# A change to a kernel

A Trainium2 kernel in Tile. Each change is traced through the code before it is run; then its result is given, and at the end why.

## The inputs

From the reference program:

~~~python
D_MODEL = 1024
BATCH = 1
SEQ = 1024
DEPTH = 1
ML_HEADS = 4
ML_DIM = 64
ML_WIDTH = ML_HEADS * ML_DIM
ML_CHUNK = 64
CONV_W = 4
DA_HEADS = 4
DA_QK_DIM = 32
DA_V_DIM = 2 * DA_QK_DIM
DA_WIDTH = DA_HEADS * DA_V_DIM
NSA_HEADS = 8
NSA_GROUPS = 2
NSA_REP = NSA_HEADS // NSA_GROUPS
NSA_DIM = 64
NSA_WIDTH = NSA_HEADS * NSA_DIM
NSA_KV = NSA_GROUPS * NSA_DIM
CMP_BLOCK = 32
CMP_STRIDE = 16
CMP_HIDDEN = 4 * NSA_DIM
SEL_BLOCK = 64
SEL_TOPK = 16
WINDOW = 512
Q_BLOCK = 128
D_MIX = ML_WIDTH + DA_WIDTH + NSA_WIDTH
D_FF = 4 * D_MODEL
EPS = 1e-6
FORCE_SCORE = 1e4
IN_SIZES = (ML_WIDTH, ML_WIDTH, ML_WIDTH, ML_WIDTH, ML_HEADS, ML_HEADS,
            2 * DA_HEADS * DA_QK_DIM, 2 * DA_HEADS * DA_QK_DIM, DA_WIDTH,
            NSA_WIDTH, NSA_KV, NSA_KV, NSA_KV, NSA_KV, NSA_KV, NSA_KV, 3 * NSA_HEADS)
IN_COLS = sum(IN_SIZES)
kernel_name = 'hybrid_mlstm_diffattn_nsa_block'
F32 = jnp.float32
_drawn_inputs = setup_inputs
def setup_inputs(seed: int = 0) -> dict:
    key = jax.random.key(seed)
    ks = jax.random.split(key, 18)
    def nrm(k, shape, scale):
        return jax.random.normal(k, shape, F32) * scale
    x = nrm(ks[0], (BATCH, SEQ, D_MODEL), 1.0)
    norm1 = 1.0 + nrm(ks[1], (DEPTH, D_MODEL), 0.02)
    w_in = nrm(ks[2], (DEPTH, D_MODEL, IN_COLS), D_MODEL ** -0.5)
    ml_conv = nrm(ks[3], (DEPTH, CONV_W, 2 * ML_WIDTH), CONV_W ** -0.5)
    ig_bias = nrm(ks[4], (DEPTH, ML_HEADS), 0.1)
    fg_bias = jnp.linspace(3.0, 6.0, ML_HEADS, dtype=F32)[None, :] + nrm(ks[5], (DEPTH, ML_HEADS), 0.01)
    ml_gate_bias = jnp.concatenate([ig_bias, fg_bias], axis=-1)
    ml_norm = 1.0 + nrm(ks[6], (DEPTH, ML_WIDTH), 0.02)
    da_lambda = nrm(ks[7], (DEPTH, 4, DA_QK_DIM), 0.1)
    da_norm = 1.0 + nrm(ks[8], (DEPTH, DA_WIDTH), 0.02)
    nsa_pe = nrm(ks[9], (DEPTH, 2, CMP_BLOCK, NSA_DIM), 0.1)
    nsa_w1 = nrm(ks[10], (DEPTH, 2, CMP_BLOCK * NSA_DIM, CMP_HIDDEN), (CMP_BLOCK * NSA_DIM) ** -0.5)
    nsa_w2 = nrm(ks[11], (DEPTH, 2, CMP_HIDDEN, NSA_DIM), CMP_HIDDEN ** -0.5)
    w_out = nrm(ks[12], (DEPTH, D_MIX, D_MODEL), D_MIX ** -0.5)
    norm2 = 1.0 + nrm(ks[13], (DEPTH, D_MODEL), 0.02)
    w_ff1 = nrm(ks[14], (DEPTH, D_MODEL, D_FF), D_MODEL ** -0.5)
    w_ff2 = nrm(ks[15], (DEPTH, D_FF, D_MODEL), D_FF ** -0.5)
    final_norm = 1.0 + nrm(ks[16], (D_MODEL,), 0.02)
    return {'x': x, 'norm1': norm1, 'w_in': w_in, 'ml_conv': ml_conv, 'ml_gate_bias': ml_gate_bias,
            'ml_norm': ml_norm, 'da_lambda': da_lambda, 'da_norm': da_norm, 'nsa_pe': nsa_pe,
            'nsa_w1': nsa_w1, 'nsa_w2': nsa_w2, 'w_out': w_out, 'norm2': norm2,
            'w_ff1': w_ff1, 'w_ff2': w_ff2, 'final_norm': final_norm}
def setup_inputs(seed=0):
    import zlib
    import numpy as np
    out = dict(_drawn_inputs(seed))
    spreads = {}
    factors = {'ml_norm': 83.631,
     'da_norm': 110.864,
     'nsa_pe': 38.638,
     'norm2': 12.252,
     'final_norm': 23.56,
     'nsa_w1': 3.465,
     'nsa_w2': 2.956}
    for name, (base, spread) in spreads.items():
        noise = np.random.default_rng([zlib.crc32(name.encode()), seed]).standard_normal(out[name].shape)
        drawn = base * np.exp(spread * noise) if base else spread * noise
        out[name] = jnp.asarray(drawn.astype(out[name].dtype))
    for name, factor in factors.items():
        out[name] = (out[name] * factor).astype(out[name].dtype)
    return out
~~~

## The kernel

This version passes the check below. Parts that the changes do not touch are left out, as marked.

~~~python
import math
from contextlib import ExitStack
import concourse.bass as bass
import concourse.tile as tile
from concourse import mybir
from concourse._compat import with_exitstack
F32 = mybir.dt.float32
F32R = mybir.dt.float32r
BF16 = mybir.dt.bfloat16
AF = mybir.ActivationFunctionType
ALU = mybir.AluOpType
AX = mybir.AxisListType
PSUM = bass.MemoryType.PSUM
P = 128
S = 1024
D = 1024
NT = S // P
KT = D // P
# ... lines 19 to 28 left out
def kernel_body(
    ctx: ExitStack,
    tc: tile.TileContext,
    x: bass.AP,
    norm1: bass.AP,
    w_in: bass.AP,
    ml_conv: bass.AP,
    ml_gate_bias: bass.AP,
    ml_norm: bass.AP,
    da_lambda: bass.AP,
    da_norm: bass.AP,
    nsa_pe: bass.AP,
    nsa_w1: bass.AP,
    nsa_w2: bass.AP,
    w_out: bass.AP,
    norm2: bass.AP,
    w_ff1: bass.AP,
    w_ff2: bass.AP,
    final_norm: bass.AP,
    out: bass.AP,
):
# ... lines 50 to 52 left out
    w_in_r = w_in[0].rearrange("(kt p) c -> p kt c", p=P)
    w_out_r = w_out[0].rearrange("(kt p) c -> p kt c", p=P)
    w1_r = w_ff1[0].rearrange("(kt p) c -> p kt c", p=P)
    w2_r = w_ff2[0].rearrange("(kt p) c -> p kt c", p=P)
    def rows_bc(src, n, off=0):
        return bass.AP(tensor=src.tensor, offset=src.offset + off, ap=[[0, P], [1, n]])
    const = ctx.enter_context(tc.tile_pool(name="const", bufs=1))
    sm = ctx.enter_context(tc.tile_pool(name="sm", bufs=3))
# ... lines 61 to 69 stand in the diff
    def unit(name, shape=(P, 1024), dt=F32):
        v = up.tile([P, UW], dt, tag="u", name=name)[:, 0:math.prod(shape[1:])]
        return v.rearrange("p (a b) -> p a b", a=shape[1]) if len(shape) == 3 else v
    groups = {}
    turns = {}
    def bank(name, shape=(P, 512), tag="d"):
        ids = groups[tag]
        turns[tag] = turns.get(tag, -1) + 1
        i = ids[turns[tag] % len(ids)]
        return mm.tile(list(shape), F32, tag=f"p{i}", name=name, bufs=1)
# ... lines 80 to 82 left out
    set_banks(d=range(7), pre=(7,))
    def merge(*streams):
# ... lines 85 to 87 left out
        while True:
            live = [i for i, (st, _) in enumerate(streams) if pos[i] < len(st)]
# ... lines 90 to 96 left out
    def merged(*streams):
        res = []
        def rec(c, fn):
            return c, (lambda: res.append((c, fn)))
        merge(*[([rec(c, fn) for c, fn in st], w) for st, w in streams])
        return res
    def small(name, n, dt=F32, p=P, bufs=None):
        return sm.tile([p, n], dt, tag=name, name=name, bufs=bufs)
    def hi_lo(src, hi, lo, scale=1.0, eng=nc.vector):
        nc.scalar.activation(hi, src, AF.Copy, scale=scale)
        if scale == 1.0:
            eng.tensor_tensor(lo, src, f32(hi), op=ALU.subtract)
        else:
            nc.vector.scalar_tensor_tensor(lo, src, scale, f32(hi), op0=ALU.mult, op1=ALU.subtract)
    ident = const.tile([P, P], F32, name="ident")
    nc.gpsimd.memset(ident, 0.0)
    nc.gpsimd.affine_select(out=ident, in_=ident, compare_op=ALU.not_equal, fill=1.0, base=0,
                            pattern=[[-1, P]], channel_multiplier=1)
    identb = const.tile([P, P], BF16, name="identb")
    nc.vector.tensor_copy(identb, ident)
    mhalf = const.tile([P, 32], F32, name="mhalf")
    nc.vector.memset(mhalf, -0.5)
    sg0 = const.tile([P, 1], F32, name="sg0")
    tc.keep_in_program_order(nc.scalar.activation(sg0, mhalf[:, 0:1], AF.Sigmoid))
    def rstd_of(name, ss, n, width):
        v = small(name + "_v", n)
        nc.vector.tensor_scalar(v, ss, 1.0 / width, EPS, op0=ALU.mult, op1=ALU.add)
        r = small(name + "_r", n)
        nc.gpsimd.tensor_tensor(r, v, mhalf[:, :n], op=ALU.pow)
        return r
    def norm_pre(name, xt, g_bc, t):
        junk = unit(f"{name}_j{t}")
        ss = small("n_ss", 1)
        nc.scalar.activation(junk, xt, AF.Square, accum_out=ss)
        r = rstd_of("n", ss, 1, D)
        nc.vector.scalar_tensor_tensor(junk, xt, r[:, 0:1], g_bc, op0=ALU.mult, op1=ALU.mult)
        return junk
    def norm_post(name, xs, dst_hi, dst_lo, t):
        h, tt = t // 4, t % 4
        for z in range(2):
            pt = bank(f"{name}_pt{t}_{z}", (P, 4, P))
            for k in range(4):
                kt = 4 * z + k
                nc.tensor.transpose(pt[:, k, :], xs[:, kt * P:(kt + 1) * P], ident)
            his, los = ([d[h][2 * z + u][:, :, tt * P:(tt + 1) * P] for u in range(2)] for d in (dst_hi, dst_lo))
            for u in range(2):
                nc.scalar.copy(his[u], pt[:, 2 * u:2 * u + 2, :])
            for u in range(2):
                nc.vector.tensor_tensor(los[u], pt[:, 2 * u:2 * u + 2, :], f32(his[u]), op=ALU.subtract)
    def T_tiles(name):
        return [[unit(f"{name}{h}_{q}", (P, 2, 512), F32R) for q in range(4)] for h in range(2)]
    hTh = T_tiles("hTh")
    hTl = T_tiles("hTl")
    g1 = unit("g1")
# ... lines 151 to 168 left out
    gns = const.tile([P, NT, 24], F32, name="gns")
    wstk = ExitStack()
    wT = wstk.enter_context(tc.tile_pool(name="wT", bufs=2))
# ... lines 172 to 178 left out
        st = {}
# ... lines 180 to 236 left out
        for _ in range(n):
# ... lines 238 to 256 left out
    def proj_T(name, c0, evac):
        st = {}
        def load():
            st["raw"] = wT.tile([P, KT, P], F32, tag="raw", name=f"{name}_raw", bufs=2)
# ... lines 261 to 277 left out
        for _, fn in tasks:
# ... lines 279 to 338 left out
    nc.vector.tensor_reduce(hm, ident[0:NR, 0:NR].rearrange("p (c h) -> p h c", h=4), axis=AX.X, op=ALU.add)
    par = mlp.tile([NR, 2, 64], F32, name="par", bufs=1)
    nc.vector.tensor_reduce(par[:, :, 0:1], ident[0:NR, 0:NR].rearrange("p (n a) -> p a n", a=2), axis=AX.X, op=ALU.add)
    nc.vector.tensor_copy(par[:, :, 1:64], par[:, :, 0:1].to_broadcast([NR, 2, 63]))
    msk = mlp.tile([NR, 2 * NT], F32, name="msk", bufs=1)
    nc.vector.tensor_reduce(msk, ident[0:NR, 0:NR].rearrange("p (n a) -> p n a", a=2), axis=AX.X, op=ALU.add)
# ... lines 345 to 371 left out
    def pre_gates():
        nc.vector.tensor_scalar(l_a, fpre, -1.0, None, op0=ALU.mult)
        nc.vector.tensor_tensor(l_a, l_a, fpre, op=ALU.min)
        nc.scalar.activation(l_a, l_a, AF.Exp)
        nc.scalar.activation(l_a, l_a, AF.Ln, bias=1.0)
        nc.vector.tensor_scalar(logf, fpre, 0.0, None, op0=ALU.min)
        nc.vector.tensor_tensor(logf, logf, l_a, op=ALU.subtract)
    def pre_cumsum():
        pb_ = bank("mlb", tag="pre")
# ... lines 381 to 383 left out
    def pre_rows():
        pr = bank("mlr", tag="pre")
        nc.tensor.transpose(pr[0:NR, 0:P], bu[:, 0].rearrange("p c h -> p (c h)"), ident)
        nc.tensor.transpose(pr[0:NR, P:2 * P], bu[:, 1].rearrange("p c h -> p (c h)"), ident)
        nc.vector.tensor_copy(bT, pr[0:NR, 0:P])
        nc.vector.tensor_copy(uT, pr[0:NR, P:2 * P])
        nc.vector.tensor_tensor_scan(cmx, zrow, uT, -3.0e38, ALU.add, ALU.max)
        nc.vector.tensor_copy(gl[:, 0:1], bT[:, P - 1:P])
        nc.vector.tensor_copy(gl[:, 1:2], cmx[:, P - 1:P])
    def pre_stab():
        p1 = bank("mlp1", tag="pre")
        nc.tensor.transpose(p1[0:1, 0:NR], gl[:, 0:1], ident[0:NR, 0:NR])
        nc.tensor.transpose(p1[0:1, NR:2 * NR], gl[:, 1:2], ident[0:NR, 0:NR])
        nc.vector.tensor_copy(g1r, p1[0:1, 0:2 * NR])
        for c in range(NT - 1):
            a, b = slice(4 * c, 4 * c + 4), slice(4 * c + 4, 4 * c + 8)
            nc.vector.tensor_tensor(mrd[:, b], mp[:, a], g1r[:, NR + 4 * c:NR + 4 * c + 4], op=ALU.max)
            nc.vector.tensor_tensor(mp[:, b], f32(mrd[:, b]), g1r[:, a], op=ALU.add)
    def pre_weights():
        p2 = bank("mlp2", tag="pre")
        nc.tensor.transpose(p2[0:NR, 0:1], mp, ident[0:1, 0:1])
        nc.vector.tensor_copy(mcol[:, 0:1], p2[0:NR, 0:1])
        nc.vector.tensor_scalar(cm, cmx, mcol[:, 0:1], None, op0=ALU.max)
        nc.vector.tensor_scalar(mcol[:, 1:2], cmf[:, P - 1:P], -1.0, None, op0=ALU.mult)
        for h in range(4):
            nc.vector.tensor_scalar(cmD[:, h % 2, h // 2, :], cmf, hm[:, h:h + 1], None, op0=ALU.mult)
        nc.scalar.activation(er, cmf, AF.Exp, bias=mcol[:, 0:1], scale=-1.0)
        nc.scalar.activation(uT, uT, AF.Exp, bias=mcol[:, 1:2])
        nc.vector.tensor_tensor(bT, bT, cmf, op=ALU.add)
        nc.scalar.activation(bT, bT, AF.Exp, scale=-1.0)
    def pre_cols():
        pcol = bank("mlcol", tag="pre")
        for i, rows in enumerate((er, uT, bT)):
            nc.tensor.transpose(pcol[:, i * NR:(i + 1) * NR], rows, ident[0:NR, 0:NR])
        nc.vector.tensor_copy(cols.rearrange("p a c h -> p (a c h)"), pcol[:, 0:3 * NR])
        nc.vector.tensor_scalar(cols[:, 1], cols[:, 1], 0.125, None, op0=ALU.mult)
# ... lines 420 to 428 stand in the diff
    def ml_a(c):
        ck = slice(c * P, (c + 1) * P)
        pa = [bank(f"mla{c}_{a}", (P, 4, P), "ma") for a in range(2)]
        for a in range(2):
            nc.tensor.matmul(pa[a][:, 2:4, :], selr[:, c:c + 1].to_broadcast([NR, P]), cmD[:, a], start=True, stop=True)
        for h in range(4):
            r = slice(64 * (h % 2), 64 * (h % 2) + 64)
            nc.tensor.matmul(pa[h % 2][:, h // 2, :], mlk[h // 2][r, ck], mlq[h // 2][r, ck], start=True, stop=True)
        Et = mlp.tile([P, 2, 2, P], F32, tag="E", name=f"E{c}", bufs=2)
        for h in range(4):
            nc.scalar.activation(Et[:, h % 2, h // 2, :], pa[h % 2][:, 2 + h // 2, :], AF.Exp,
                                 bias=u_t[:, c, h:h + 1], scale=-1.0)
# ... lines 441 to 443 left out
        for a in range(2):
            nc.vector.scalar_tensor_tensor(Wt[:, a], pa[a][:, 0:2, :], 0.125, Et[:, a], op0=ALU.mult, op1=ALU.mult)
        kw_ = None
        if c < NT - 1:
            pk = bank(f"mlkt{c}", tag="mk")
            for j in range(2):
                nc.tensor.transpose(pk[:, j * P:(j + 1) * P], mlk[j][:, ck], ident)
            kw_ = mlp.tile([P, 4, 64], F32, tag="kw", name=f"kw{c}", bufs=2)
            nc.vector.tensor_tensor(kw_, pk[:, 0:256].rearrange("p (h d) -> p h d", h=4),
                                    cols[:, 1, c, :, None].to_broadcast([P, 4, 64]), op=ALU.mult)
        ml_st[c] = Wt, kw_
    def ml_b(c):
        ck = slice(c * P, (c + 1) * P)
        Wt, kw_ = ml_st.pop(c)
        pn = [bank(f"mln{c}_{a}", tag="mn") for a in range(2)]
        if c < NT - 1:
            for h in range(4):
                r0 = 64 * (h % 2)
                o = 65 * (h // 2)
                nc.tensor.matmul(pn[1][r0:r0 + 64, o:o + 65], kw_[:, h, :], vaug[:, c, h, :], start=True, stop=True)
# ... lines 464 to 468 left out
        if c < NT - 1:
            Cn, Cp = Cst[c % 2], Cst[(c - 1) % 2]
            for j in range(2):
                for a in range(2):
                    rs, cs = slice(64 * a, 64 * a + 64), slice(65 * a, 65 * a + 65)
                    new = pn[1][rs, 65 * j:65 * j + 65]
                    if c == 0:
                        nc.vector.tensor_copy(Cn[rs, j, cs], new)
                    else:
                        nc.vector.scalar_tensor_tensor(Cn[rs, j, cs], Cp[rs, j, cs], slast[rs, c, j:j + 1], new,
                                                       op0=ALU.mult, op1=ALU.add)
        num = mlp.tile([P, 4, 65], F32, tag="num", name=f"num{c}", bufs=2)
        intra = pn[0][:, 0:260].rearrange("p (h d) -> p h d", h=4)
        if c > 0:
            for j in range(2):
                nc.vector.tensor_tensor(num[:, 2 * j:2 * j + 2, :], pn[j][:, 260:390].rearrange("p (a d) -> p a d", a=2),
                                        cols[:, 0, c, 2 * j:2 * j + 2, None].to_broadcast([P, 2, 65]), op=ALU.mult)
            nc.vector.tensor_tensor(num, num, intra, op=ALU.add)
        else:
            nc.vector.tensor_copy(num, intra)
        den = small("mlden", 4)
        nc.vector.scalar_tensor_tensor(den, num[:, :, 64], -1.0, num[:, :, 64], op0=ALU.mult, op1=ALU.max)
        nc.vector.tensor_tensor(den, den, cols[:, 2, c, :], op=ALU.max)
        nc.vector.reciprocal(den, den)
        y = mlp.tile([P, 256], F32, tag="y", name=f"mly{c}", bufs=2)
        nc.vector.tensor_tensor(y.rearrange("p (h d) -> p h d", h=4), num[:, :, 0:64],
                                den[:, :, None].to_broadcast([P, 4, 64]), op=ALU.mult)
# ... lines 496 to 502 stand in the diff
            ml_tasks.append((2.0, lambda c=c: ml_a(c + 1)))
        ml_tasks.append((2.2, lambda c=c: ml_b(c)))
    def proj_staged(nm, c0, dst, scale):
        d = {}
        def ev(h, pt):
            if h == 0:
                d["h"], d["l"] = unit(nm + "_sh", dt=F32R), unit(nm + "_sl", dt=F32R)
            hs = slice(512 * h, 512 * h + 512)
# ... lines 511 to 516 left out
    def proj_keys(br, c0):
        bi = "sw".index(br)
        def ev(h, pt):
            if h == 0:
                for g in range(2):
                    KH[br, g] = unit(f"KH{br}{g}", dt=F32R)
                    KL[br, g] = unit(f"KL{br}{g}", dt=F32R)
                    nc.vector.tensor_copy(KL[br, g][64:96, :], ident[64:96, 64 + bi:65 + bi].to_broadcast([32, S]))
            hs = slice(512 * h, 512 * h + 512)
            for g in range(2):
                r = slice(64 * g, 64 * g + 64)
                o = slice(64 - 64 * g, 128 - 64 * g)
                nc.scalar.copy(KH[br, g][r, hs], pt[r, :])
                nc.scalar.copy(KH[br, g][o, hs], pt[r, :])
# ... lines 531 to 533 left out
    def proj_cmp(nm, c0):
        def ev(h, pt):
            if h == 0:
                raws[nm] = [unit(f"{nm}T{g}") for g in range(2)]
            for g in range(2):
                dst = raws[nm][g]
                r = slice(64 * g, 64 * g + 64)
                eng = nc.scalar.copy if g == 0 else nc.vector.tensor_copy
                eng(dst[0:64, 512 * h:512 * h + 512], pt[r, :])
                if h == 0:
                    eng(dst[64:128, 0:511], pt[r, 1:512])
                else:
                    eng(dst[64:128, 511:1023], pt[r, :])
        return proj_T(nm, c0, ev)
    NCB = 63
    w2c = mlp.tile([P, 2, 2, 64], F32, name="w2c", bufs=1)
    pe2 = const.tile([P, 2, 16], F32, name="pe2")
    kcs_h = const.tile([P, 2, 64], F32R, name="kcs_h")
    kcs_l = const.tile([P, 2, 64], F32R, name="kcs_l")
    vcs = const.tile([P, 2, 2, 64], F32, name="vcs")
    def cmp_setup():
        nc.sync.dma_start(w2c, nsa_w2[0].rearrange("v (k p) d -> p v k d", p=P))
        pe_raw = unit("pe_raw")[0:32, 0:P]
        nc.sync.dma_start(pe_raw, nsa_pe[0].rearrange("v (a b) d -> (v a) (b d)", b=2))
        pe_ps = bank("pe_ps", tag="pre")
        nc.tensor.transpose(pe_ps[:, 0:32], pe_raw, ident[0:32, 0:32])
        nc.vector.tensor_copy(pe2.rearrange("p a b -> p (a b)"), pe_ps[:, 0:32])
        nc.gpsimd.memset(vcs, 0.0)
    def compress(v, nm):
        st = {}
        w1v = nsa_w1[0, v].rearrange("(a p) f -> p a f", p=P)
        def part(a4):
            if a4 == 0:
                st["pb"] = bank(f"cmp{nm}", tag="pre")
                st["w"] = []
                for i in range(2):
                    st["w"].append(unit(f"w1{nm}{i}", (P, 4, 256)))
                    nc.sync.dma_start(st["w"][i], w1v[:, 4 * i:4 * i + 4, :])
            elif a4 < 3:
                st["w"].append(unit(f"w1{nm}{a4 + 1}", (P, 4, 256)))
                nc.sync.dma_start(st["w"][a4 + 1], w1v[:, 4 * a4 + 4:4 * a4 + 8, :])
            pb, w1t = st["pb"], st["w"][a4]
            for aa in range(4):
                a = 4 * a4 + aa
                blk = mlp.tile([P, 2 * NCB], F32, tag="blk", name=f"blk{nm}{a}", bufs=3)
                for g in range(2):
                    src = raws[nm][g].rearrange("p (c s) -> p c s", s=16)
                    o = (2 * a) // 16
                    nc.vector.tensor_scalar(blk[:, g * NCB:(g + 1) * NCB], src[:, o:o + NCB, (2 * a) % 16],
                                            pe2[:, v, a:a + 1], None, op0=ALU.add)
                nc.tensor.matmul(pb[0:2 * NCB, 0:256], blk, w1t[:, aa, :], start=(a == 0), stop=(a == 15))
        def fin():
            pb = st["pb"]
            gl_ = unit(f"gelu{nm}")
            hid, hb, g_t = (gl_[0:2 * NCB, 256 * i:256 * i + 256] for i in range(3))
            nc.scalar.copy(hb, pb[0:2 * NCB, 0:256])
            nc.vector.tensor_tensor(g_t, hb, hb, op=ALU.mult)
            nc.vector.tensor_scalar(g_t, g_t, 0.044715, 1.0, op0=ALU.mult, op1=ALU.add)
            nc.vector.tensor_tensor(g_t, g_t, hb, op=ALU.mult)
            nc.scalar.activation(g_t, g_t, AF.Tanh, scale=math.sqrt(2.0 / math.pi))
            nc.vector.scalar_tensor_tensor(hb, g_t, 1.0, hb, op0=ALU.add, op1=ALU.mult)
            ph = bank(f"cmph{nm}", tag="pre")
            for m in range(2):
                nc.tensor.transpose(ph[:, m * 2 * NCB:(m + 1) * 2 * NCB], hb[:, m * P:(m + 1) * P],
                                    ident[0:2 * NCB, 0:2 * NCB])
            hid = gl_[:, 0:4 * NCB]
            kcf = gl_[:, 768:1024]
            nc.vector.tensor_copy(hid, ph[:, 0:4 * NCB])
            po = bank(f"cmpo{nm}", tag="pre")
            if v == 0:
                for m in range(2):
                    nc.tensor.matmul(po[0:64, 0:2 * NCB], w2c[:, 0, m, :], hid[:, m * 2 * NCB:(m + 1) * 2 * NCB],
# ... lines 606 to 608 left out
                nc.vector.tensor_scalar(kf[:, :, 0:NCB], po[0:64, 0:2 * NCB].rearrange("p (g c) -> p g c", g=2),
                                        0.5, None, op0=ALU.mult)
                for r in range(2):
                    rs = slice(64 * r, 64 * r + 64)
                    nc.vector.tensor_copy(kcs_h[rs], kf)
                    nc.vector.tensor_tensor(kcs_l[rs], kf, f32(kcs_h[0:64]), op=ALU.subtract)
            else:
                for g in range(2):
                    for m in range(2):
                        nc.tensor.matmul(po[0:NCB, g * 64:(g + 1) * 64],
                                         hid[:, m * 2 * NCB + g * NCB:m * 2 * NCB + (g + 1) * NCB],
                                         w2c[:, 1, m, :], start=(m == 0), stop=(m == 1))
                for r in range(2):
                    nc.vector.tensor_scalar(vcs[64 * r:64 * r + NCB, :, r, :], po[0:NCB, 0:P].rearrange("p (g d) -> p g d", g=2),
                                            0.5, None, op0=ALU.mult)
        return [(1.8, lambda a4=a4: part(a4)) for a4 in range(4)] + [(0.5, fin)]
    cmp_setup()
    das = {(n, j): proj_staged(f"da{n}{j}", c0 + P * j, lambda z, n=n, j=j: da_d["qk".index(n), j, z],
                               32.0 ** -0.5 if n == "q" else 1.0) for j in range(2) for n, c0 in (("q", C_DAQ), ("k", C_DAK))}
    nqs = [proj_staged(f"nq{j}", C_NSQ + P * j, lambda z, j=j: nq_d[z, j], 0.125) for j in range(4)]
    kds = [proj_keys("s", C_KS), proj_keys("w", C_KW)]
    gk, gv = proj_cmp("kc", C_KC), proj_cmp("vc", C_VC)
    fill = [gk, gv, das["q", 0], das["k", 0], das["q", 1], das["k", 1]]
    tk = ahead(fill + nqs + kds)
# ... lines 633 to 637 left out
    set_banks(d=(0, 1), ma=(2, 3), mn=(4, 5), mk=(6,), pre=(7,))
# ... lines 639 to 641 left out
    mdiag = const.tile([P, P], BF16, name="mdiag")
    nc.gpsimd.memset(mdiag, 0.0)
    nc.gpsimd.affine_select(out=mdiag, in_=mdiag, compare_op=ALU.is_ge, fill=NEG, base=0,
                            pattern=[[-1, P]], channel_multiplier=1)
    mtail = const.tile([P, P], BF16, name="mtail")
    nc.gpsimd.memset(mtail, 0.0)
    nc.gpsimd.affine_select(out=mtail, in_=mtail, compare_op=ALU.is_gt, fill=NEG, base=0,
                            pattern=[[1, P]], channel_multiplier=-1)
    mcmp = const.tile([P, NT, 64], BF16, name="mcmp")
# ... lines 651 to 658 stand in the diff
    nc.sync.dma_start(gda, rows_bc(da_norm, 256))
    nc.vector.tensor_scalar(gda, gda, 1.0 - LAM_INIT, None, op0=ALU.mult)
    def dtile(name, shape, tag, dt=F32):
        return wkd.tile(shape, dt, tag=tag, name=name, bufs={"big": 5, "hd": 3, "dq": 2}[tag])
    nlam = const.tile([P, 1], F32, name="nlam")
    def da_lam():
# ... lines 665 to 669 left out
        nc.vector.tensor_tensor(lp, l4[:, 0:4:2, :], l4[:, 1:4:2, :], op=ALU.mult)
        lam_s = small("lam_s", 2, bufs=1)
        nc.vector.tensor_reduce(lam_s, lp, axis=AX.X, op=ALU.add)
        nc.scalar.activation(lam_s, lam_s, AF.Exp)
        nc.vector.tensor_tensor(nlam, lam_s[:, 1:2], lam_s[:, 0:1], op=ALU.subtract)
        nc.vector.tensor_scalar(nlam, nlam, -LAM_INIT, None, op0=ALU.add)
    dk = {}
    def da_keys(j):
        for jj in range(4):
            K = unit(f"dK{j}{jj}", dt=F32R)
            for b in range(2):
                src = da_d[1, j, b, 32 * jj:32 * jj + 32, :]
                nc.sync.dma_start(f32(K[64 * b:64 * b + 64]), bass.AP(tensor=src.tensor, offset=src.offset,
                                                                     ap=[[0, 2], [S, 32], [1, S]]))
            dk[4 * j + jj] = K
    def da_query(j, qt, st):
        Q = dtile(f"dQ{j}_{qt}", [P, 4, P], "dq", F32R)
        for i in range(4):
            src = da_d[0, j, i % 2, :, qt * P:(qt + 1) * P]
            nc.sync.dma_start(f32(Q[32 * i:32 * i + 32]), bass.AP(tensor=src.tensor, offset=src.offset,
                                                                 ap=[[S, 32], [32 * S, 4], [1, P]]))
        st["Q"] = Q
    def da_score(j, qt, hh, st):
        kl = P * (qt + 1)
        if hh == 0:
            st["rden"] = small("da_rden", 2, bufs=4)
            st["att"] = []
        dens = small("da_den", 4, bufs=4)
        ps_ = []
        for m in range(2):
            mp_ = 4 * j + 2 * hh + m
            Q, K = st["Q"][:, 2 * hh + m, :], dk[mp_]
            nm = small("da_nm", 2, bufs=8)
            s_ = []
            for z, n0 in enumerate(range(0, kl, 512)):
                n1 = min(n0 + 512, kl)
                b = bank(f"das{mp_}_{qt}_{z}", tag="ds")
# ... lines 707 to 710 left out
                s_.append((b, n0, n1))
            if len(s_) == 2:
                nc.vector.tensor_tensor(nm[:, 0:1], nm[:, 0:1], nm[:, 1:2], op=ALU.min)
            p_ = dtile(f"dap{mp_}_{qt}", [P, S], "big")
            for z, (b, n0, n1) in enumerate(s_):
                nc.scalar.activation(p_[:, n0:n1], b[:, 0:n1 - n0], AF.Exp, bias=nm[:, 0:1],
                                     accum_out=dens[:, 2 * z + m:2 * z + m + 1])
            ps_.append(p_)
        if kl > 512:
            nc.vector.tensor_tensor(dens[:, 0:2], dens[:, 0:2], dens[:, 2:4], op=ALU.add)
        rden = st["rden"]
        nc.vector.reciprocal(rden[:, hh:hh + 1], dens[:, 0:1])
        cf = small("da_cf", 1, bufs=4)
        nc.vector.reciprocal(cf, dens[:, 1:2])
        nc.vector.scalar_tensor_tensor(cf, cf, dens[:, 0:1], nlam, op0=ALU.mult, op1=ALU.mult)
        nc.vector.scalar_tensor_tensor(ps_[0][:, :kl], ps_[1][:, :kl], cf[:, 0:1], ps_[0][:, :kl],
                                       op0=ALU.mult, op1=ALU.add)
        st["att"].append(ps_[0])
    def da_pv(j, qt, k0, st):
        n = min(4, qt + 1 - k0)
        if k0 == 0:
            st["po"] = bank(f"dao{j}_{qt}", tag="po")
        aT = []
        for hh in range(2):
            pt = bank(f"daT{j}_{qt}_{k0}_{hh}", tag="dt")
            for k in range(n):
                nc.tensor.transpose(pt[:, k * P:(k + 1) * P], st["att"][hh][:, (k0 + k) * P:(k0 + k + 1) * P], ident)
            a_ = dtile(f"daPT{j}_{qt}_{k0}_{hh}", [P, 512], "hd")
            nc.scalar.copy(a_[:, :n * P], pt[:, :n * P])
            aT.append(a_)
        for k in range(n):
            kt = k0 + k
            for hh in range(2):
                h = 2 * j + hh
                nc.tensor.matmul(st["po"][64 * hh:64 * hh + 64, 0:P], dav[kt // 4][:, kt % 4, h * 64:(h + 1) * 64],
                                 aT[hh][:, k * P:(k + 1) * P], start=(kt == 0), stop=(kt == qt))
    def da_fin(j, qt, st):
        po = st["po"]
        oT = dtile(f"daoT{j}_{qt}", [P, P], "hd")
        nc.scalar.copy(oT, po[:, 0:P])
        nc.tensor.transpose(po[:, P:2 * P], oT, ident)
        y = dtile(f"day{j}_{qt}", [P, 3, P], "hd")
# ... lines 753 to 759 stand in the diff
        prev = None
        for qt in range(NT):
            st = sts[qt]
            sc_t = [(0.12 * (qt + 1) + 0.2, lambda qt=qt, hh=hh, st=st: da_score(j, qt, hh, st)) for hh in range(2)]
            if qt + 1 < NT:
                sc_t.insert(0, (0.1, lambda qt=qt: da_query(j, qt + 1, sts[qt + 1])))
            tasks += sc_t if prev is None else merged((sc_t, 1.0), (prev, 1.0))
            prev = [(0.44 * min(4, qt + 1 - k0), lambda qt=qt, k0=k0, st=st: da_pv(j, qt, k0, st))
                    for k0 in range(0, qt + 1, 4)] + [(0.1, lambda qt=qt, st=st: da_fin(j, qt, st))]
        return tasks + prev
    x2 = {}
# ... lines 771 to 777 stand in the diff
    def wo_part(part, t):
        if part == 0:
# ... lines 780 to 789 stand in the diff
        else:
            m_ = [dtile(f"mT{z}{part}_{t}", [P, 4, P], "hd", F32R) for z in "hl"]
        hi_lo(pt, *m_)
        for n in range(2):
            ns_ = slice(512 * n, 512 * n + 512)
            po = bank(f"wo{part}_{t}_{n}", tag="d")
            i = 0
            for k in range(4):
                for a, b in ((0, 0), (1, 0), (0, 1)):
                    nc.tensor.matmul(po, m_[a][:, k, :], wo[4 * part + k][b][:, ns_], start=(i == 0), stop=(i == 11))
                    i += 1
            nc.vector.tensor_tensor(x2[t][:, ns_], x2[t][:, ns_], po, op=ALU.add)
    def wo_tasks(part, ts):
        return [(4.0, lambda t=t: wo_part(part, t)) for t in ts]
    def wo_loads(part):
        return [(0.5, lambda k=k: wo_load(4 * part + k)) for k in range(4)]
    set_banks(d=(0, 1), ds=(2, 3, 4, 5), dt=(6,), po=(7,))
# ... lines 807 to 815 left out
    def ntile(name, shape, tag):
        return wkn.tile(shape, F32, tag=tag, name=name, bufs={"pt": 3, "acc": 4, "hc": 3, "ot": 2, "y": 3}[tag])
# ... lines 818 to 820 left out
    def ns_q(qt):
        st = ns_st[qt]
        st["y"] = ntile(f"yns{qt}", [P, 512], "y")
        QS = unit(f"QS{qt}", (P, 8, P), F32R)
        M2 = unit(f"M2{qt}", (P, 8, P), F32R)
        for dst, z in ((QS[0:64], 0), (QS[64:128], 1), (M2[0:64], 0)):
            src = nq_d[z, 0, :, qt * P:(qt + 1) * P]
            nc.sync.dma_start(f32(dst), bass.AP(tensor=src.tensor, offset=src.offset,
                                                ap=[[S, 64], [64 * S, 8], [1, P]]))
# ... lines 830 to 836 stand in the diff
            st["c"] = bank(f"nsc{qt}", tag="ch")
            nc.tensor.matmul(st["c"].rearrange("p (h c) -> p h c", h=8), identb,
                             mcmp[:, qt, None, :].to_broadcast([P, 8, 64]), start=True, stop=False)
        h, z = i // 2, i % 2
        nc.tensor.matmul(st["c"][:, h * 64:(h + 1) * 64], st["QS"][:, h, :], (kcs_h, kcs_l)[z][:, h // 4, :],
                         start=False, stop=(i == 15))
    def ns_cmp(qt):
        st = ns_st[qt]
        gt = gns[:, qt, :].rearrange("p (h b) -> p h b", b=3)
        sps = st["c"]
        nmc = small("nmc", 8)
        nc.vector.tensor_reduce(nmc, sps.rearrange("p (h c) -> p h c", h=8), axis=AX.X, op=ALU.max, negate=True)
        nc.vector.tensor_scalar(nmc, nmc, 1e29, None, op0=ALU.min)
        pc = ntile(f"pc{qt}", [P, 8, 64], "hc")
        dn = small("nsd", 8, bufs=2)
        for h in range(8):
            nc.scalar.activation(pc[:, h, :], sps[:, h * 64:(h + 1) * 64], AF.Exp, bias=nmc[:, h:h + 1],
                                 accum_out=dn[:, h:h + 1])
        nc.vector.tensor_scalar(dn, dn, 1e-30, None, op0=ALU.max)
        nc.vector.reciprocal(dn, dn)
        nc.vector.tensor_tensor(dn, dn, gt[:, :, 0], op=ALU.mult)
        nc.vector.tensor_tensor(pc, pc, dn[:, :, None].to_broadcast([P, 8, 64]), op=ALU.mult)
        pt = bank(f"nscT{qt}", tag="ch")
        for j in range(4):
            nc.tensor.transpose(pt[:, j * P:(j + 1) * P], pc[:, 2 * j:2 * j + 2, :].rearrange("p a c -> p (a c)"), ident)
# ... lines 862 to 870 stand in the diff
        return k0, qt + 1 - k0
    def ns_max(qt):
        st = ns_st[qt]
        tasks = []
        cs = [(0.1, lambda i=i: ns_cmp_score(qt, i)) for i in range(16)]
        for bi, br in enumerate(("s", "w")):
            k0, nk = ns_range(br, qt)
            kl = nk * P
            for pi, off in enumerate(range(0, kl, 512)):
                w = min(512, kl - off)
                nb = 512 // w
                def piece(h0, bi=bi, br=br, pi=pi, off=off, w=w, nb=nb, k0=k0, kl=kl):
                    hs = range(h0, min(8, h0 + nb))
                    mx_ = bank(f"nsm{br}{qt}_{off}_{h0}", tag="mx")
# ... lines 885 to 887 left out
                    if br == "w" and qt >= 4 and off == 0:
                        mk.append((0, mtail))
                    if off + w == kl:
                        mk.append((w - P, mdiag))
                    for i, h in enumerate(hs):
# ... lines 893 to 898 left out
                    for z, (c0, m) in enumerate(mk):
                        nc.tensor.matmul(m3[:, :, c0:c0 + P], identb, m[:, None, :].to_broadcast([P, n, P]),
                                         start=False, stop=(z == len(mk) - 1))
                    dst = (st["nm"] if pi == 0 else st["nm2"])[:, 8 * bi + h0:8 * bi + h0 + n]
                    nc.vector.tensor_reduce(dst, m3, axis=AX.X,
                                            op=ALU.max, negate=True)
                    if pi == 1 and h0 + n >= 8:
                        a = st["nm"][:, 8 * bi:8 * bi + 8]
                        nc.vector.tensor_tensor(a, a, st["nm2"][:, 8 * bi:8 * bi + 8], op=ALU.min)
                for h0 in range(0, 8, nb):
                    tasks.append((0.42 * w * min(nb, 8) / 1000.0 + 0.05, lambda h0=h0, f=piece: f(h0)))
        def rows():
            pt = bank(f"nsr{qt}", tag="rw")
            nc.tensor.transpose(pt[0:16, 0:P], st["nm"], ident)
            mr = small("ns_mr", P, F32R, 16, bufs=1)
            nc.vector.tensor_copy(mr, pt[0:16, 0:P])
            for bi in range(2):
                nc.sync.dma_start(f32(st["M2"][64 + bi:65 + bi, :, :]), f32(mr[8 * bi:8 * bi + 8, :]))
        tasks.append((0.15, rows))
        return [(0.05, lambda: ns_q(qt))] + tasks + [(CC + 0.05, lambda: (run(cs), ns_cmp(qt)))]
    def ns_attn(qt):
        st = ns_st[qt]
        units = [(bi, br, k) for bi, br in enumerate(("s", "w")) for k in range(ns_range(br, qt)[1])]
        tasks = []
        def score(bi, br, k):
            k0, nk = ns_range(br, qt)
            ks = slice((k0 + k) * P, (k0 + k + 1) * P)
            pT = ntile(f"nsp{br}{qt}_{k}", [P, 1024], "pt").rearrange("p (g c) -> p g c", g=2)
            for g in range(2):
                gs = slice(4 * g, 4 * g + 4)
                s_ = bank(f"nst{br}{qt}_{k}_{g}", tag="st")
                nc.tensor.matmul(s_, KL[br, g][0:66, ks], st["M2"][0:66, gs, :], start=True, stop=False)
                nc.tensor.matmul(s_, KH[br, g][:, ks], st["QS"][:, gs, :], start=False, stop=True)
                nc.scalar.activation(pT[:, g, :], s_, AF.Exp)
# ... lines 933 to 940 left out
        def pv_(bi, br, k):
            k0, nk = ns_range(br, qt)
            kt = k0 + k
            pT = st["p", br, k]
            if k == 0:
                st["o", br] = bank(f"nso{br}{qt}", tag="ot")
            for g in (1, 0):
                c0 = P * bi + 64 * g
                nc.tensor.matmul(st["o", br][64 * g:64 * g + 64, :], vsw[kt // 4][:, kt % 4, c0:c0 + 64], pT[:, g, :],
                                 start=(k == 0), stop=(k == nk - 1))
            if nk == 1:
                st["acc", br] = [pT[:, g, :] for g in range(2)]
            elif k == 1:
                acc = [ntile(f"acc{br}{qt}_{g}", [P, 512], "acc") for g in range(2)]
                nc.gpsimd.tensor_tensor(acc[0], st["p", br, 0][:, 0], pT[:, 0], op=ALU.add)
                nc.vector.tensor_tensor(acc[1], st["p", br, 0][:, 1], pT[:, 1], op=ALU.add)
                st["acc", br] = acc
            elif k > 1:
                acc = st["acc", br]
                nc.gpsimd.tensor_tensor(acc[0], acc[0], pT[:, 0], op=ALU.add)
                nc.vector.tensor_tensor(acc[1], acc[1], pT[:, 1], op=ALU.add)
            if k == nk - 1:
                oT = ntile(f"nsoT{br}{qt}", [P, 4, P], "ot")
                nc.scalar.copy(oT.rearrange("p r q -> p (r q)"), st["o", br])
                st["oT", br] = oT
        for i, u in enumerate(units):
            tasks.append((0.9, lambda u=u: score(*u)))
            if i > 0:
                tasks.append((1.1, lambda u=units[i - 1]: pv_(*u)))
        tasks.append((0.9, lambda u=units[-1]: pv_(*u)))
# ... lines 971 to 999 stand in the diff
    merge((da[-CUT:], 1.0), (wo_loads(0) + merged((ns_max(ORDER[0]), 1.0), (wo_tasks(0, T0), 1.0)), 1.0))
    set_banks(st=(0, 1), ot=(2,), ch=(3,), mt=(7,), rw=(3,), mx=(4, 5), d=(6, 7))
    F0 = (1, 2, 1, 2, 1, 0, 0, 0)
    F1 = (0, 0, 0, 0, 1, 1, 2, 2)
    FIN = 2
    FC = 256
    ff_first = []
    def ff_early(i):
        raw, hi, lo = (dtile(f"f1{z}0_{i}", [P, 4, FC], "big", F32 if z == "r" else F32R) for z in "rhl")
        nc.sync.dma_start(raw, w1_r[:, 4 * i:4 * i + 4, 0:FC])
        hi_lo(raw, hi, lo)
        ff_first.append((hi, lo))
    FE = 6
    t0, t1 = [t for t in range(NT) if t not in T0], list(ORDER)
    for i, qt in enumerate(ORDER):
# ... lines 1015 to 1032 left out
    g2 = unit("g2")
    nc.sync.dma_start(g2, rows_bc(norm2, D))
    for t in ORDER:
        xs = norm_pre("n2", x2[t], g2, t)
        nc.gpsimd.dma_start(x2_d[t * P:(t + 1) * P, :], x2[t])
        if h2h[t // 4][0] is None:
            for q in range(4):
                h2h[t // 4][q] = unit(f"h2h{t // 4}_{q}", (P, 2, 512), F32R)
                h2l[t // 4][q] = unit(f"h2l{t // 4}_{q}", (P, 2, 512), F32R)
# ... lines 1042 to 1053 left out
    def ff_load(c):
        raws = []
        for i in range(2):
            r = unit(f"f1r{c}_{i}", (P, 4, FC))
            nc.sync.dma_start(r, w1_r[:, 4 * i:4 * i + 4, c * FC:(c + 1) * FC])
            raws.append(r)
# ... lines 1060 to 1062 left out
    def ff1_plain(c, w):
        for m in range(2):
            for h in (1, 0):
                pt = bank(f"ff1_{c}_{m}_{h}")
                i = 0
                for kt in range(KT):
                    wh, wl = (w[kt // 4][z][:, kt % 4, m * P:(m + 1) * P] for z in range(2))
                    for a, b in ((wh, h2h), (wl, h2h), (wh, h2l)):
                        nc.tensor.matmul(pt, a, T_mov(b, kt, h), start=(i == 0), stop=(i == 23))
# ... lines 1072 to 1074 left out
                nc.vector.tensor_tensor(r_, r_, r_, op=ALU.mult)
# ... lines 1076 to 1078 left out
    def side_split(t, dst, name):
        hi, lo = unit(f"{name}h{len(dst[0])}", (P, 2, 512), F32R), unit(f"{name}l{len(dst[0])}", (P, 2, 512), F32R)
# ... lines 1081 to 1109 left out
        for z, src in enumerate((a11, a12, s2, s3, a22, s1, s4)):
# ... lines 1111 to 1124 left out
        def sum_(pt, s_, dst=None):
# ... lines 1126 to 1179 left out
    def ff2(i, ops, fin=False):
        for t in range(NT):
            ts_ = slice(t * P, (t + 1) * P)
            for n in range(2):
# ... lines 1184 to 1190 left out
                add = nc.vector.tensor_tensor(x2[t][:, ns_], x2[t][:, ns_], pt, op=ALU.add)
# ... lines 1192 to 1215 left out
    def fin_rstd(t):
# ... lines 1217 to 1219 left out
        rs = small("n_r", 1)
        nc.gpsimd.tensor_tensor(rs, v, mhalf[:, 0:1], op=ALU.pow)
        fin_st[t] = junk, rs
    def fin_out(t, parts, which=None):
        junk, rs = fin_st[t]
# ... lines 1225 to 1243 left out
def kernel(**inputs):
# ... lines 1245 to 1251 left out
    for name in _INS:
        a = _np.ascontiguousarray(inputs[name])
        arrays[f"in_{name}_dram"] = a
        args.append(nc.dram_tensor(f"in_{name}_dram", a.shape, _mybir.dt.from_np(a.dtype), kind="ExternalInput").ap())
    for i, (shape, dtype) in enumerate(_OUTS):
        dt = _mybir.dt.from_np(_np.dtype(dtype))
        args.append(nc.dram_tensor(f"out_{i}_dram", shape, dt, kind="ExternalOutput").ap())
# ... lines 1259 to 1262 left out
~~~

## The check

Each version is built for the chip and then run in the instruction-level simulator with its race detector on. The run must end, and the outputs must be finite and agree with the reference within bounds. A version can fail by a data race, a semaphore race, a deadlock, NaN or inf, wrong values, a read of memory that it has not written, or a refusal by the build. The simulator fills memory that was never written with NaN and refuses most reads of bytes that still belong to an earlier tile. Tile gives a tile its slot at its first write; tiles of one tag take their slots in the order in which the code first writes them, while other ready work may be reordered; a deadlock over slots is found when the kernel is built.

## Change 1, to the kernel above

~~~diff
--- before.py
+++ after.py
@@ -61,9 +61,11 @@
     up = ctx.enter_context(tc.tile_pool(name="up", bufs=32))
     mm = ctx.enter_context(tc.tile_pool(name="mm", bufs=6, space=PSUM))
     dr = ctx.enter_context(tc.tile_pool(name="dr", bufs=1, space=bass.MemoryType.DRAM))
-    mix_d = dr.tile([2, S, 512], F32, name="mix_d")
+    mix_d = dr.tile([S, 512], F32, name="mix_d")
     da_d = dr.tile([2, 2, 2, P, S], F32, name="da_d")
     nq_d = dr.tile([2, 4, P, S], F32, name="nq_d")
+    gate_d = dr.tile([24, S], F32, name="gate_d")
+    mixT_d = dr.tile([NT, P, 512], F32, name="mixT_d")
     act_d = dr.tile([DFF // P, P, S], F32, name="act_d")
     x2_d = dr.tile([S, D], F32, name="x2_d")
     UW = 1056
@@ -420,9 +422,18 @@
         nc.vector.tensor_scalar(msk, msk, er[:, P - 1:P], None, op0=ALU.mult)
         nc.tensor.matmul(pcol[:, 128:128 + 2 * NT], par.rearrange("p a m -> p (a m)"), msk, start=True, stop=True)
         nc.vector.tensor_copy(slast.rearrange("p c j -> p (c j)"), pcol[:, 128:128 + 2 * NT])
+    def pre_gate_rows():
+        gT = unit("gT")
+        for z in range(2):
+            pg = bank(f"gT{z}", tag="pre")
+            for t in range(4):
+                nc.tensor.transpose(pg[0:24, t * P:(t + 1) * P], gns[:, 4 * z + t, :], ident)
+            nc.scalar.copy(gT[0:24, 512 * z:512 * z + 512], pg[0:24, :])
+        nc.sync.dma_start(gate_d, gT[0:24, :])
     pC = proj_tok("pC", [(C_DAV, 256)], 8, evC)
     pD = proj_tok("pD", [(C_VS, P), (C_VW, P)], 16, evD)
     pre = [(1.0, f) for f in (pre_gates, pre_cumsum, pre_rows, pre_stab, pre_weights, pre_cols)]
+    pre.append((3.0, pre_gate_rows))
     merge((ahead([pB, pC, pD] + [ml_conv_silu(j) for j in range(4)], done=2), 1.0), (pre, 1.0))
     mlq, mlk = mlqk[:2], mlqk[2:]
     ml_st = {}
@@ -496,7 +507,7 @@
         nc.vector.tensor_tensor(y, y, o_sb[c // 4][:, c % 4, :], op=ALU.mult)
         yv = o_sb[c // 4][:, c % 4, :]
         head_norm("ml", mlp.tile([P, 256], F32, tag="sq", name=f"mlsq{c}", bufs=1), y, yv, gml, 4)
-        nc.sync.dma_start(mix_d[0, c * P:(c + 1) * P, 0:256], yv)
+        nc.sync.dma_start(mix_d[c * P:(c + 1) * P, 0:256], yv)
     ml_tasks = [(2.0, lambda: ml_a(0))]
     for c in range(NT):
         if c + 1 < NT:
@@ -651,8 +662,8 @@
     nc.gpsimd.memset(mcmp, 0.0)
     nc.gpsimd.affine_select(out=mcmp, in_=mcmp, compare_op=ALU.is_ge, fill=NEG, base=-31,
                             pattern=[[P, NT], [-16, 64]], channel_multiplier=1)
-    ones32 = const.tile([P, 32], F32, name="ones32")
-    nc.vector.memset(ones32, 1.0)
+    ones64 = const.tile([P, 64], F32, name="ones64")
+    nc.vector.memset(ones64, 1.0)
     dstk = ExitStack()
     wkd = dstk.enter_context(tc.tile_pool(name="wkd", bufs=2, side="right"))
     gda = wkd.tile([P, 256], F32, name="gda", bufs=1)
@@ -753,7 +764,7 @@
         nc.vector.tensor_tensor(y[:, 0].rearrange("p (h d) -> p h d", h=2), po[:, P:2 * P].rearrange("p (h d) -> p h d", h=2),
                                 st["rden"][:, :, None].to_broadcast([P, 2, 64]), op=ALU.mult)
         head_norm("da", y[:, 1], y[:, 0], y[:, 2], gda[:, P * j:P * (j + 1)], 2)
-        nc.sync.dma_start(mix_d[0, qt * P:(qt + 1) * P, 256 + P * j:256 + P * (j + 1)], y[:, 2])
+        nc.sync.dma_start(mix_d[qt * P:(qt + 1) * P, 256 + P * j:256 + P * (j + 1)], y[:, 2])
     def da_tasks(j):
         sts = [dict() for _ in range(NT)]
         tasks = [(0.1, lambda: da_query(j, 0, sts[0]))]
@@ -771,7 +782,12 @@
     wo = {}
     def wo_load(kt):
         raw = unit(f"wor{kt}")
-        nc.sync.dma_start(raw, w_out_r[:, kt, :])
+        if kt < 4:
+            nc.sync.dma_start(raw, w_out_r[:, kt, :])
+        else:
+            for g in range(2):
+                r0 = 512 + 256 * g + 64 * (kt - 4)
+                nc.sync.dma_start(raw[64 * g:64 * g + 64], w_out[0, r0:r0 + 64, :])
         hi, lo = unit(f"woh{kt}", dt=F32R), unit(f"wol{kt}", dt=F32R)
         hi_lo(raw, hi, lo, eng=nc.gpsimd if kt < 4 else nc.vector)
         wo[kt] = hi, lo
@@ -780,10 +796,13 @@
             x2[t] = unit(f"x2_{t}")
             nc.sync.dma_start(x2[t], x[t * P:(t + 1) * P, :])
         src = dtile(f"mix{part}_{t}", [P, 512], "dq")
-        nc.sync.dma_start(src, mix_d[part, t * P:(t + 1) * P, :])
-        pt = bank(f"mT{part}_{t}", (P, 4, P), "mt")
-        for k in range(4):
-            nc.tensor.transpose(pt[:, k, :], src[:, k * P:(k + 1) * P], ident)
+        nc.sync.dma_start(src, mix_d[t * P:(t + 1) * P, :] if part == 0 else mixT_d[t])
+        if part == 0:
+            pt = bank(f"mT{part}_{t}", (P, 4, P), "mt")
+            for k in range(4):
+                nc.tensor.transpose(pt[:, k, :], src[:, k * P:(k + 1) * P], ident)
+        else:
+            pt = src.rearrange("p (r q) -> p r q", r=4)
         if part == 0 and t in T0:
             m_ = dtile(f"mT{part}_{t}", [P, 8, P], "big", F32R)
             m_ = m_[:, 0:4, :], m_[:, 4:8, :]
@@ -830,7 +849,6 @@
         st["QS"], st["M2"] = QS, M2
         st["nm"] = small("ns_nm", 16, bufs=3)
         st["nm2"] = small("ns_nm2", 16, bufs=3)
-        st["cf"] = small("ns_cf", 24, bufs=4)
     def ns_cmp_score(qt, i):
         st = ns_st[qt]
         if i == 0:
@@ -862,9 +880,12 @@
         pcT = ntile(f"pcT{qt}", [P, 4, P], "hc")
         nc.scalar.copy(pcT.rearrange("p j q -> p (j q)"), pt)
         py = bank(f"nscy{qt}", tag="ch")
-        for j in range(4):
-            nc.tensor.matmul(py[:, j * P:(j + 1) * P], pcT[:, j, :], vcs[:, j // 2].rearrange("p a d -> p (a d)"),
-                             start=True, stop=True)
+        for jj in range(2):
+            for a in range(2):
+                for g in range(2):
+                    rs, r = slice(64 * (a ^ g), 64 * (a ^ g) + 64), 2 * jj + (a ^ g)
+                    nc.tensor.matmul(py[64 * g:64 * g + 64, r * P:(r + 1) * P], vcs[rs, g, a ^ g, :], pcT[rs, 2 * g + jj, :],
+                                     start=True, stop=True)
         nc.scalar.copy(st["y"], py)
     def ns_range(br, qt):
         k0 = 0 if br == "s" else max(0, qt - 4)
@@ -971,29 +992,23 @@
         return tasks
     def ns_fin(qt):
         st = ns_st[qt]
-        gt = gns[:, qt, :].rearrange("p (g r b) -> p g r b", g=2, b=3)
-        pd = bank(f"nsd{qt}", tag="ch")
-        for i, (br, g) in enumerate((b, g) for b in ("s", "w") for g in range(2)):
-            nc.tensor.matmul(pd[32 * i:32 * i + 32, :], ones32, st["acc", br][g], start=True, stop=True)
-        dsb = ntile(f"dsb{qt}", [P, 4, P], "hc")
-        nc.scalar.copy(dsb.rearrange("p r q -> p (r q)"), pd)
-        pt = bank(f"nsdT{qt}", (P, 4, P), "ch")
-        for r in range(4):
-            nc.tensor.transpose(pt[:, r, :], dsb[:, r, :], ident)
-        cf = st["cf"][:, 0:16].rearrange("p (b g r) -> p b g r", b=2, g=2)
-        nc.vector.reciprocal(cf, pt.rearrange("p r (b g z) -> p b g r z", b=2, g=2)[:, :, :, :, 0])
-        for bi in range(2):
-            nc.vector.tensor_tensor(cf[:, bi], cf[:, bi], gt[:, :, :, 1 + bi], op=ALU.mult)
+        G = unit(f"G{qt}", (P, 2, 512))
+        for g in range(2):
+            src = gate_d[12 * g + 1:12 * g + 2, qt * P:(qt + 1) * P]
+            for bi in range(2):
+                nc.sync.dma_start(G[64 * g:64 * g + 64, bi, :].rearrange("p (r q) -> p r q", r=4),
+                                  bass.AP(tensor=src.tensor, offset=src.offset + bi * S, ap=[[0, 64], [3 * S, 4], [1, P]]))
         y = st["y"]
         for bi, br in enumerate(("s", "w")):
-            pt = bank(f"nsy{br}{qt}", (P, 4, P), "ch")
-            for r in range(4):
-                nc.tensor.transpose(pt[:, r, :], st["oT", br][:, r, :], ident)
-            tmp = ntile(f"ytmp{br}{qt}", [P, 2, 4, 64], "hc")
-            nc.vector.tensor_tensor(tmp, pt.rearrange("p r (g d) -> p g r d", g=2),
-                                    cf[:, bi, :, :, None].to_broadcast([P, 2, 4, 64]), op=ALU.mult)
-            nc.gpsimd.tensor_tensor(y, y, tmp.rearrange("p g r d -> p (g r d)"), op=ALU.add)
-        nc.sync.dma_start(mix_d[1, qt * P:(qt + 1) * P, :], y)
+            pd = bank(f"nsd{br}{qt}", tag="ch")
+            for g in range(2):
+                nc.tensor.matmul(pd[64 * g:64 * g + 64, :], ones64, st["acc", br][g], start=True, stop=True)
+            rd = ntile(f"rd{br}{qt}", [P, 512], "hc")
+            nc.vector.reciprocal(rd, pd)
+            nc.gpsimd.tensor_tensor(rd, rd, G[:, bi, :], op=ALU.mult)
+            nc.vector.tensor_tensor(rd, rd, st["oT", br].rearrange("p r q -> p (r q)"), op=ALU.mult)
+            nc.gpsimd.tensor_tensor(y, y, rd, op=ALU.add)
+        nc.sync.dma_start(mixT_d[qt], y)
     ORDER = list(range(NT))[::-1]
     T0 = (0,)
     set_banks(d=(0,), ch=(0,), mt=(0,), rw=(4,), ds=(2, 3), mx=(4, 5, 1), dt=(6,), po=(7,))
~~~

### Trace

1. Hunks in order.
- H1: `mix_d` becomes [S,512]. New DRAM tiles `gate_d` [24,S] and `mixT_d` [8,128,512].
- H2: new `pre_gate_rows`: unit `gT` (tag u), bank tag "pre" (p7), reads `gns`, writes `gate_d`. Appended to `pre` with cost 3.0.
- H3, H5: `mix_d` stores lose the leading index 0.
- H4: `ones32` becomes `ones64` [128,64].
- H6: `wo_load` for kt≥4 loads two 64-row pieces of `w_out`.
- H7: `wo_part` part 1 reads `mixT_d[t]`, with no transpose and no "mt" bank.
- H8: `st["cf"]` removed.
- H9: `py` (tag "ch") gets eight 64×64×128 matmuls in place of four full ones.
- H10: `ns_fin` uses unit `G`, bank `pd` ("ch") and `rd` (tag hc), and stores to `mixT_d[qt]`.

2. H9, values. `pt[:, j*P:(j+1)*P]` is the transpose of `pc[:, 2j:2j+2, :]`, so `pcT` partition 64a'+c, slot j, holds head 2j+a', block c. The new loop has `rs` = 64(a^g) and slot j = 2g+jj, so the head is 4g+2jj+(a^g) = 4g+r. `vcs[64*r:64*r+NCB, :, r, :]` holds V of group g at rows 64r in slot r, so `vcs[rs, g, a^g, :]` is the filled block. Rows 63 and 127 are zero from `nc.gpsimd.memset(vcs, 0.0)`. The output at partition 64g+d, column r·128+q is head 4g+r transposed. All eight (g,r) pairs occur once, so `nc.scalar.copy(st["y"], py)` reads only written bytes. The arithmetic is right.

3. H9, written-bits. Every matmul has `start=True, stop=True`. A later start clears bits over its bank and quadrants but leaves the data. Nothing accumulates, so earlier columns keep their values.

4. H9, row tiles. The Trainium skill, TensorE: Matmul & The Clock Gate, says the row tile comes from the operands' start partition and the column tile from the output's. The loop in issue order:
- jj0 a0 g0: rows 0–63, output partitions 0–63, columns 0:128.
- jj0 a0 g1: rows 64–127, output 64–127, columns 128:256.
- jj0 a1 g0: rows 64–127, output 0–63, columns 128:256.
- jj0 a1 g1: rows 0–63, output 64–127, columns 0:128.
- jj1 repeats the pattern at columns 256:512; the last matmul has rows 0–63, output 64–127, columns 256:384.

All eight write the one tile `py`, which is [128,512] fp32, 2 KiB per partition, one bank.

5. Can two row tiles write the same bank and quadrant at once? Neighbours 1 and 2 use different row tiles but different quadrants (0–1 against 2–3). Matmuls 1 and 3 use row tiles 0 and 64 and both write quadrants 0–1. The same holds for pairs 2/4, 3/5, 4/6, 5/7 and 6/8. The Trainium skill, PSUM — Partial Sum Buffer, says different row tiles must not access one bank at the same time and software has to synchronise them. It also says two such writes into one bank × quadrant raise the collision error, and that guarding goes by bank × quadrant, not by address. Disjoint columns therefore do not help.

6. Does the XOR order separate 1 and 3? Matmul 2 sits on tile (64,64), matmul 1 on (0,0), matmul 3 on (64,0). These are distinct array tiles. The TensorE page measures tiled matmuls starting about 4 ns apart and overlapping. They start and end in program order, but the end of 1 does not come before the start of 3. Each streams 128 columns, far longer than two such gaps. Tile gives two TensorE instructions queue order only, and no semaphore or other-engine dependency stands between these eight. The replaced loop used all 128 rows per matmul, so it had a single row tile. `ml_a` keeps the row tiles apart with one bank each: `pa[h % 2]` with `r = slice(64 * (h % 2), ...)`. Pair 1/3 is an unordered bank conflict, reached at the first `ns_cmp`, for qt = 7.

7. H2, who writes `gns` before the read? `gns` is [128,8,24]. Its writers, probably `evC` and `evD` among them given the 8 and 16 arguments of `pC` and `pD`, are left out, as is the body of `merge`. `pre_gate_rows` comes after six tasks of cost 1.0 in a stream merged with the `pC`/`pD` stream. If it is traced before the last `gns` write, the transposes read unwritten bytes. The printed lines do not decide this.

8. H2, shapes and bank. The input `gns[:, 4z+t, :]` is [128,24] and the output is `pg[0:24, t*128:(t+1)*128]`; t = 0..3 fills columns 0:512. z=0 writes `gT` 0:512 and z=1 writes 512:1024, so the DMA of `gT[0:24, :]` matches `gate_d` [24,1024]. Tag p7 has `bufs=1`. `pcol`, `gT0` and `gT1` are each fully read within their own task before the next allocation, so no slot cycle forms.

9. H10, gates. A gate's index is 12g+3r+b. The source offset is row 12g+1+bi, with step 3S over r, so it reads b = 1+bi. The largest row is 13+1+9 = 23, inside 24. The zero step is on the source side, where repeats are allowed. The destination covers partitions 64g.., both bi, and 512 columns, so `G` is fully written.

10. H10, compute. `ones64` (K=128, M=64) against `acc` [128,512] gives the key sums on partitions 64g..64g+63. Both matmuls use the full rows and different column tiles, which may share a bank. `rd` is filled by VectorE from PSUM. The GpSimd operands `rd`, `G` and `y` are all SBUF and start at partition 0. `oT` has layout (g d),(r q), the same as `y` from step 2. Tag hc (3 slots) takes two `rd` per call where it took three tiles before. `G` adds one live unit out of 32; total unit pressure cannot be formed from the printed lines.

11. H6, H7. For part 1, `m_[a][:, k, :]` has partition 64g+d for head 4g+k. The needed `w_out` row is 512+256g+64k+d, which equals `r0`+d with k = kt−4. For kt=7, g=1 the rows are 960..1023, in bounds. `hi_lo` now reads SBUF `src`, legal for ScalarE and VectorE. The "dq" slot is released after `hi_lo`, within the same task. `mixT_d[t]` is written by the `ns_fin` store, in the role `mix_d[1]` had; the scheduling lines are left out. H3 and H5 write columns 0:256 and 256:512, and part 0 reads 0:512. Among the printed lines, `st["cf"]` and `ones32` were used only in the removed block.

12. Weighing. Layouts, indices and bounds close in steps 2 and 8 to 11. The `gns` read of step 7 would come earlier in the run, but it rests on omitted lines and is only possible. The conflict of steps 5 and 6 stands on printed lines and occurs for every qt. The forecast is a PSUM bank conflict between row tiles in `py`, with some chance that the builder refuses it first or that the detector accepts the alternating order.

Verdict before the run: it fails with a data race (chance of passing: 27 in 100).

### Result

The version failed with a data race.

~~~text
PsumBankConflict: PSUM bank conflict (core 0): PE WRITE(nscy7_5009) and the earlier PE WRITE(nscy7_5009) both use PSUM bank 1, partitions 0-31, and nothing orders them: the earlier instruction is PE instruction #2526 and engine PE is only synchronized with PE instructions through #2524. PSUM collision: two Tensor Engine matmuls from different row tiles (stationary operands at SBUF partitions 0 and 64, tiling mode 64x64) write the same PSUM bank quadrant (partitions 0-63 and 0-63) without ordering. The PE array runs different row tiles of one tiling mode concurrently; on trn2 this is NRT error 1004 (PSUM_COLLISION) at 4 or more fp32 columns per matmul and silently wrong sums at 1-2 columns.
Prior Instruction I-5010 :  PE Matmult wait:S[Activation_49]>=375 out=[dt.float32@nscy7_5009_set:[[512, 64], [1, 128]]] in=[dt.float32@pcT7_5007_set:[[512, 64], [1, 128]], dt.float32@vcs_1691_set:[[256, 64], [1, 64]]] start_tensor_calc=True stop_tensor_calc=True tile_size=(64, 64) tile_position=(0, 0) 
Current Instruction I-5012 :  PE Matmult out=[dt.float32@nscy7_5009_set+128:[[512, 64], [1, 128]]] in=[dt.float32@pcT7_5007_set+32768:[[512, 64], [1, 128]], dt.float32@vcs_1691_set+16448:[[256, 64], [1, 64]]] start_tensor_calc=True stop_tensor_calc=True tile_size=(64, 64) tile_position=(64, 0) 
~~~

## Trying a fix

Steps 4 to 6 found it: I-5010, PE instruction #2526 at tile_position (0, 0), and I-5012 at (64, 0) are matmuls 1 and 3 on `nscy7_5009`. The repair must keep one row tile; `vcs` is zero outside each slot's half, so all 128 rows can be contracted.

~~~diff
--- before.py
+++ after.py
@@ -884,6 +884,6 @@
             for a in range(2):
                 for g in range(2):
-                    rs, r = slice(64 * (a ^ g), 64 * (a ^ g) + 64), 2 * jj + (a ^ g)
-                    nc.tensor.matmul(py[64 * g:64 * g + 64, r * P:(r + 1) * P], vcs[rs, g, a ^ g, :], pcT[rs, 2 * g + jj, :],
+                    r = 2 * jj + (a ^ g)
+                    nc.tensor.matmul(py[64 * g:64 * g + 64, r * P:(r + 1) * P], vcs[:, g, a ^ g, :], pcT[:, 2 * g + jj, :],
                                      start=True, stop=True)
         nc.scalar.copy(st["y"], py)
~~~

All eight matmuls now start at partition 0 with 128 rows, so only column tiles 0 and 64 remain, which write separate quadrants. The other head's finite rows meet zeros from `memset(vcs, 0.0)`, so values stay. No tile or bank is added. The matmuls of `ns_fin` and `pv_` already use full rows. What remains is a fault that the stop at qt = 7 hid: the new gate and output layout. Chance of passing: 88 in 100.

The patched version passed the check.

The run confirms that one row tile suffices and that the zeros in `vcs` leave the values within bounds; it does not test other hunks alone, and the patched version was not run on a chip. It cures the fault: the eight group-wise products and the transposed output stay. Given up is the 64-row contraction. Keeping one row tile was not the only repair, as "must" above has it: one `py` tile for each row half (`a ^ g`), with its written columns copied out before the next, would also do.

## Why change 1 failed

The rule comes from the Trainium skill, PSUM — Partial Sum Buffer: two TensorE writes from different row tiles of one tiling mode must not meet in one bank × quadrant unsynchronised, whatever their columns. Before the change these lines used four matmuls over all 128 rows, a single row tile.

A chip would be harmed too: the same page reports error 1004 from 4 fp32 columns per matmul, and these write 128 (not run).

The trace in hindsight. The forecast was right, and steps 4 to 6 decided it. The guess in step 7 that `evC` and `evD` write `gns` rests on the 8 and 16 arguments of `pC` and `pD`; the writers themselves are left out. Step 7 rested on left-out lines, the writers of `gns` and the body of `merge`, as did the `mixT_d` ordering in step 11 and the unit pressure in step 10. The failing run stopped at the race, so it does not settle them all; the patched version leaves `pre_gate_rows`, `ns_fin`, `wo_load` and `wo_part` as they are and passed, which shows that none of these three doubts was a fault in the simulator. The doubts of step 12 are settled as well: the build accepted the kernel, and the detector rejected the alternating order.

To carry over. When a 128-row matmul is split into pieces whose operands start at different SBUF partitions, list for each piece its row tile, tiling mode, bank and output quadrants; two row tiles of one tiling mode on one bank × quadrant need separate PSUM banks or quadrants, one common row tile, a wait or an explicit drain, and neither disjoint columns nor one matmul of that mode in between separates them. Where the stationary operand is zero in the other rows and the moving operand is written and finite there, contracting all 128 rows avoids the second row tile.
